# A change to a kernel

A Trainium2 kernel in Tile. Each change is traced through the code before it is run; then its result is given, and at the end why.

## The reference

~~~python
import math
import jax, jax.numpy as jnp
from jax import lax
import numpy as np
D_MODEL = 1024
BATCH = 1
SEQ = 512
DEPTH = 1
CHUNK = 64
LEFT_CHUNKS = 8
BAND = LEFT_CHUNKS + 1
N_HEADS = 16
HEAD_DIM = 64
D_ATTN = N_HEADS * HEAD_DIM
MAX_REL = 128
D_RNN = D_MODEL
N_RG_BLOCKS = 16
RG_BLOCK = D_RNN // N_RG_BLOCKS
CONV_W = 4
RG_C = 8.0
D_FF = ((8 * D_MODEL // 3 + 255) // 256) * 256
IN_COLS = 3 * D_ATTN + 2 * D_RNN + 2 * D_MODEL
EPS = 1e-6
NEG_INF = -1e30
kernel_name = "hybrid_chunked_attn_rglru_gated_block"
def rmsnorm(x, g):
    xf = x.astype(jnp.float32)
    var = jnp.mean(xf * xf, axis=-1, keepdims=True)
    return (xf * lax.rsqrt(var + EPS) * g.astype(jnp.float32)).astype(x.dtype)
def rel_bias_band(table):
    i = jnp.arange(CHUNK)[:, None]
    m = jnp.arange(BAND * CHUNK)[None, :]
    dist = i - m + LEFT_CHUNKS * CHUNK
    idx = jnp.clip(dist, -MAX_REL, MAX_REL) + MAX_REL
    return table[:, idx]
def chunked_band_attention(q, k, v, rel_table):
    B, S, _ = q.shape
    nc = S // CHUNK
    q = q.reshape(B, nc, CHUNK, N_HEADS, HEAD_DIM)
    k = k.reshape(B, nc, CHUNK, N_HEADS, HEAD_DIM)
    v = v.reshape(B, nc, CHUNK, N_HEADS, HEAD_DIM)
    pad = jnp.zeros((B, LEFT_CHUNKS, CHUNK, N_HEADS, HEAD_DIM), k.dtype)
    kp = jnp.concatenate([pad, k], axis=1)
    vp = jnp.concatenate([pad, v], axis=1)
    kb = jnp.concatenate([kp[:, j:j + nc] for j in range(BAND)], axis=2)
    vb = jnp.concatenate([vp[:, j:j + nc] for j in range(BAND)], axis=2)
    scale = 1.0 / math.sqrt(HEAD_DIM)
    s = jnp.einsum('bnqhd,bnkhd->bhnqk', q, kb).astype(jnp.float32) * scale
    s = s + rel_bias_band(rel_table).astype(jnp.float32)[None, :, None, :, :]
    key_chunk = jnp.arange(nc)[:, None] - LEFT_CHUNKS + (jnp.arange(BAND * CHUNK)[None, :] // CHUNK)
    valid = key_chunk >= 0
    s = jnp.where(valid[None, None, :, None, :], s, NEG_INF)
    p = jax.nn.softmax(s, axis=-1).astype(v.dtype)
    o = jnp.einsum('bhnqk,bnkhd->bnqhd', p, vb)
    return o.reshape(B, S, D_ATTN)
def causal_depthwise_conv(x, w, b):
    S = x.shape[1]
    xp = jnp.pad(x, ((0, 0), (CONV_W - 1, 0), (0, 0)))
    y = sum(xp[:, j:j + S] * w[j] for j in range(CONV_W))
    return y + b
def rg_lru(x, w_r, b_r, w_i, b_i, lam):
    B, S, D = x.shape
    xb = x.reshape(B, S, N_RG_BLOCKS, RG_BLOCK)
    r = jax.nn.sigmoid(jnp.einsum('bsnd,nde->bsne', xb, w_r).reshape(B, S, D) + b_r)
    i = jax.nn.sigmoid(jnp.einsum('bsnd,nde->bsne', xb, w_i).reshape(B, S, D) + b_i)
    log_a = -RG_C * r.astype(jnp.float32) * jax.nn.softplus(-lam.astype(jnp.float32))
    a = jnp.exp(log_a)
    mult = jnp.sqrt(-jnp.expm1(2.0 * log_a))
    bx = mult * (i * x).astype(jnp.float32)
    def combine(left, right):
        a1, b1 = left
        a2, b2 = right
        return a1 * a2, a2 * b1 + b2
    _, h = lax.associative_scan(combine, (a, bx), axis=1)
    return h.astype(x.dtype)
def setup_inputs(seed: int = 0) -> dict:
    key = jax.random.key(seed)
    ks = jax.random.split(key, 20)
    L = DEPTH
    def nrm(k, shape, fan_in):
        return jax.random.normal(k, shape, jnp.float32) * (fan_in ** -0.5)
    x = jax.random.normal(ks[0], (BATCH, SEQ, D_MODEL), jnp.float32)
    norm_mix_g = 1.0 + 0.05 * jax.random.normal(ks[1], (L, D_MODEL), jnp.float32)
    w_in = nrm(ks[2], (L, D_MODEL, IN_COLS), D_MODEL)
    b_merge = 0.01 * jax.random.normal(ks[3], (L, 2 * D_MODEL), jnp.float32)
    rel_table = 0.5 * jax.random.normal(ks[4], (L, N_HEADS, 2 * MAX_REL + 1), jnp.float32)
    w_attn_out = nrm(ks[5], (L, D_ATTN, D_MODEL), D_ATTN)
    conv_w = nrm(ks[6], (L, CONV_W, D_RNN), CONV_W)
    conv_b = 0.01 * jax.random.normal(ks[7], (L, D_RNN), jnp.float32)
    w_rg_r = nrm(ks[8], (L, N_RG_BLOCKS, RG_BLOCK, RG_BLOCK), RG_BLOCK)
    b_rg_r = 0.01 * jax.random.normal(ks[9], (L, D_RNN), jnp.float32)
    w_rg_i = nrm(ks[10], (L, N_RG_BLOCKS, RG_BLOCK, RG_BLOCK), RG_BLOCK)
    b_rg_i = 0.01 * jax.random.normal(ks[11], (L, D_RNN), jnp.float32)
    u = jax.random.uniform(ks[12], (L, D_RNN), jnp.float32, 0.9, 0.999)
    a0 = u ** (1.0 / RG_C)
    rg_lambda = jnp.log(a0) - jnp.log1p(-a0)
    w_rnn_out = nrm(ks[13], (L, D_RNN, D_MODEL), D_RNN)
    w_o = nrm(ks[14], (L, D_MODEL, D_MODEL), D_MODEL)
    norm_ffn_g = 1.0 + 0.05 * jax.random.normal(ks[15], (L, D_MODEL), jnp.float32)
    w_ffn_in = nrm(ks[16], (L, D_MODEL, 2 * D_FF), D_MODEL)
    w_ffn_out = nrm(ks[17], (L, D_FF, D_MODEL), D_FF)
    final_norm_g = 1.0 + 0.05 * jax.random.normal(ks[18], (D_MODEL,), jnp.float32)
    return {"x": x, "norm_mix_g": norm_mix_g, "w_in": w_in, "b_merge": b_merge,
            "rel_table": rel_table, "w_attn_out": w_attn_out, "conv_w": conv_w,
            "conv_b": conv_b, "w_rg_r": w_rg_r, "b_rg_r": b_rg_r, "w_rg_i": w_rg_i,
            "b_rg_i": b_rg_i, "rg_lambda": rg_lambda, "w_rnn_out": w_rnn_out, "w_o": w_o,
            "norm_ffn_g": norm_ffn_g, "w_ffn_in": w_ffn_in, "w_ffn_out": w_ffn_out,
            "final_norm_g": final_norm_g}
def reference(x, norm_mix_g, w_in, b_merge, rel_table, w_attn_out, conv_w, conv_b,
              w_rg_r, b_rg_r, w_rg_i, b_rg_i, rg_lambda, w_rnn_out, w_o,
              norm_ffn_g, w_ffn_in, w_ffn_out, final_norm_g):
    h = x
    splits = [D_ATTN, 2 * D_ATTN, 3 * D_ATTN, 3 * D_ATTN + D_RNN,
              3 * D_ATTN + 2 * D_RNN, 3 * D_ATTN + 2 * D_RNN + D_MODEL]
    for l in range(DEPTH):
        xn = rmsnorm(h, norm_mix_g[l])
        u = jnp.einsum('bsd,de->bse', xn, w_in[l])
        q, k, v, xr, gr, ga, gb = jnp.split(u, splits, axis=-1)
        ya = chunked_band_attention(q, k, v, rel_table[l]) @ w_attn_out[l]
        xc = causal_depthwise_conv(xr, conv_w[l], conv_b[l])
        hr = rg_lru(xc, w_rg_r[l], b_rg_r[l], w_rg_i[l], b_rg_i[l], rg_lambda[l])
        yb = (hr * jax.nn.gelu(gr)) @ w_rnn_out[l]
        gates = jax.nn.sigmoid(jnp.concatenate([ga, gb], axis=-1) + b_merge[l])
        g_a, g_b = jnp.split(gates, 2, axis=-1)
        h = h + (g_a * ya + g_b * yb) @ w_o[l]
        hn = rmsnorm(h, norm_ffn_g[l])
        gu = hn @ w_ffn_in[l]
        g, up = jnp.split(gu, 2, axis=-1)
        h = h + (jax.nn.silu(g) * up) @ w_ffn_out[l]
    return rmsnorm(h, final_norm_g)
_drawn_inputs = setup_inputs
def setup_inputs(seed=0):
    import zlib
    import numpy as np
    out = dict(_drawn_inputs(seed))
    spreads = {}
    factors = {'norm_mix_g': 2.9,
     'b_merge': 25.827,
     'conv_b': 3.199,
     'b_rg_r': 38.212,
     'b_rg_i': 34.542,
     'norm_ffn_g': 4.39}
    for name, (base, spread) in spreads.items():
        noise = np.random.default_rng([zlib.crc32(name.encode()), seed]).standard_normal(out[name].shape)
        drawn = base * np.exp(spread * noise) if base else spread * noise
        out[name] = __import__('jax').numpy.asarray(drawn.astype(out[name].dtype))
    for name, factor in factors.items():
        out[name] = (out[name] * factor).astype(out[name].dtype)
    return out
~~~

## The kernel

This version passes the check below. Parts that the changes do not touch are left out, as marked.

~~~python
from contextlib import ExitStack
import concourse.bass as bass
import concourse.tile as tile
from concourse import mybir
from concourse._compat import with_exitstack
from concourse.masks import make_identity
F32 = mybir.dt.float32
F32R = mybir.dt.float32r
AF = mybir.ActivationFunctionType
ALU = mybir.AluOpType
PSUM = bass.MemoryType.PSUM
P = 128
D = 1024
S = 512
# ... lines 15 to 28 left out
CW = 256
# ... lines 30 to 32 left out
def block_kernel(ctx: ExitStack, tc: tile.TileContext, x, norm_mix_g, w_in, b_merge, rel_table,
                 w_attn_out, conv_w, conv_b, w_rg_r, b_rg_r, w_rg_i, b_rg_i, rg_lambda,
                 w_rnn_out, w_o, norm_ffn_g, w_ffn_in, w_ffn_out, final_norm_g, out):
    nc = tc.nc
    pe, dve, act, pool, sp = nc.tensor, nc.vector, nc.scalar, nc.gpsimd, nc.sync
    def pool_of(name, bufs=1, side="left"):
        return tc.tile_pool(name=name, bufs=bufs, side=side, reuse_waits="tile")
    def opened(name, bufs=1, side="left"):
# ... lines 41 to 46 left out
    wp = ctx.enter_context(pool_of("wp", 2))
    tg_ = ctx.enter_context(pool_of("tg", 2))
# ... lines 49 to 56 left out
    def f(ap):
        return ap.bitcast(F32)
# ... lines 59 to 64 left out
    def split(hi, lo, src):
        act.activation(hi, src, AF.Copy)
        dve.tensor_sub(lo, src, f(hi))
    def split_pair(o, src):
        split(o[:, 0], o[:, 1], src)
    def cols(src, col, width=CW):
# ... lines 71 to 73 left out
    def plan(name, *parts, rows=0, kts=KT):
        index[name] = len(chunks)
        chunks.append((name, parts, rows, kts))
# ... lines 77 to 85 left out
    v_kinds = ("w11", "t1", "t2", "w22", "t3", "w21", "t4")
# ... lines 87 to 90 left out
    for kind in v_kinds:
# ... lines 92 to 98 left out
    o_kinds = ("w11", "w21", "t1", "t2", "w22", "t3", "t4")
    for kind in o_kinds:
        plan(f"o_{kind}")
    f_units = [f"f{w}{n}" for n in range(3) for w in "gu"]
    f_first = ("w11", "w21", "t4", "t1", "t2", "w22", "t3")
    for unit in f_units:
        for kind in f_first if unit == f_units[0] else v_kinds:
            plan(f"{unit}_{kind}")
    plain, paired = list(range(N_PLAIN)), list(range(N_PLAIN, FT // 2))
    def plan_out(cc, i):
        plan(f"fo{cc}_{i}", cols(w_ffn_out, cc * S, S), rows=2 * i * P, kts=2)
    def plan_block(kind, i):
        plan(f"{kind}_{i}", rows=2 * i * P)
# ... lines 112 to 117 left out
    for kind in ("t3b", "t4"):
# ... lines 119 to 123 left out
    whole, every = slice(0, CW), slice(0, S)
    raws = {}
    extra = {}
    def load(name, k):
        _, parts, rows, kts = chunks[index[name]]
        wide = sum(width for *_, width in parts)
        n = min(4 * CW // wide, kts - k)
        at = rows + k * P
        raw = wp.tile([P, n, wide], F32, tag="raw", bufs=3, name=f"raw_{name}_{k}")
        to = 0
        for src, col, width in parts:
            sp.dma_start(out=raw[:, :, to:to + width],
                         in_=src[at:at + n * P, col:col + width].rearrange("(k p) e -> p k e", p=P))
            to += width
        raws[name, k] = raw
    barrier = ["o_w11"]
    spare = [None]
    out_count = [0]
    out_room = [None]
    def out_home(name):
        n = out_count[0] = out_count[0] + 1
        pl, bufs = (wp, 4) if n % 7 in (1, 2, 3, 4) else (out_room[0], 3)
        return pl.tile([P, 2, 2, S], F32R, tag="whl", bufs=bufs, name=f"whl_{name}")
    lows = []
    def high_first(hi, lo, src):
        act.activation(hi, src, AF.Copy)
        lows.append(lambda: dve.tensor_sub(lo, src, f(hi)))
    def low_parts(n=0):
# ... lines 152 to 175 stand in the diff
        if kind == "t4":
            hl = spare[0].tile([P, 2, S], F32R, tag="act", bufs=13, name=f"whl_{name}")
        else:
            hl = out_home(name)
        if kind == "t4":
            if i not in t4_raw:
                raw = wp.tile([P, 2, S], F32, tag="raw", bufs=3, name=f"raw_{name}")
                for n, i_ in enumerate(paired[i - paired[0]:][:2]):
                    sp.dma_start(out=raw[:, n], in_=out_kept[i_][1, :, 0:S])
                    t4_raw[i_] = raw[:, n]
            raw = t4_raw[i]
        else:
            raw = wp.tile([P, 2, S], F32, tag="raw", bufs=3, name=f"raw_{name}")
        if kind == "t12":
            sp.dma_start(out=raw[:], in_=out_kept[i][:, :, S:].rearrange("c p n -> p c n"))
        elif kind == "t3b":
            sp.dma_start(out=raw[:, 0], in_=out_kept[i][0, :, 0:S])
            sp.dma_start(out=raw[:, 1], in_=w_ffn_out[rows + P:rows + 2 * P, S:])
        else:
            low_parts()
            high_first(hl[:, 0], hl[:, 1], raw)
            return lambda part, k, at=every: hl[:, part, at]
        low_parts()
        high_first(hl[:, 0], hl[:, 1], raw[:])
        return lambda part, k, at=every: hl[:, part, k, at]
    v_t1, v_t2 = [], []
    def v_raw(kind, kh, half, u):
        raw = wp.tile([P, 2, S], F32, tag="raw", bufs=3, name=f"raw_v_{kind}_{kh}{half}{u}")
        at = kh * S + u * CW
        for n, gr in enumerate(v_groups[half]):
            sp.dma_start(out=raw[:, :, n * CW:(n + 1) * CW],
                         in_=w_in[at:at + CW, C_V + gr * CW:C_V + (gr + 1) * CW].rearrange("(k p) e -> p k e", p=P))
        return raw[:]
    def v_weight_sums(u):
        b11, b12, b22 = v_raw("t", 0, 0, u), v_raw("t", 0, 1, u), v_raw("t", 1, 1, u)
        t1, t2 = (aw.tile([P, 2, S], F32, tag="v", bufs=4, name=f"v_t{n}_{u}")[:] for n in (1, 2))
        dve.tensor_sub(t1, b12, b11)
        dve.tensor_sub(t2, b22, t1)
        v_t1.append(t1)
        v_t2.append(t2)
    def v_weights(kind):
        hl = [wp.tile([P, 2, 2, S], F32R, tag="whl", bufs=4, name=f"whl_v_{kind}_{u}") for u in range(2)]
        for u in range(2):
            if kind == "t1":
                src = v_t1[u]
            elif kind in ("t2", "t4"):
                src = v_t2[u]
            elif kind == "t3":
                src = v_raw(kind, 0, 0, u)
                tc.keep_in_program_order(dve.tensor_sub(src, v_t2[u], src))
            else:
                src = v_raw(kind, int(kind[1]) - 1, int(kind[2]) - 1, u)
                if kind == "w21":
# ... lines 229 to 233 left out
    def kept_block(dst, w, kh, half, u):
        at = kh * S + u * CW
        sp.dma_start(out=dst, in_={"o": w_o, "f": w_ffn_in}[w][at:at + CW, half * S:half * S + S].rearrange("(k p) e -> p k e", p=P))
    def sums_kept(pl, w, u):
        tiles = [pl.tile([P, 2, S], F32R, tag=f"b{n}", name=f"{w}_b{n}_{u}")[:] for n in range(4)]
        b11, b12, b21, b22 = (f(b) for b in tiles)
        for n, b in enumerate((b11, b12, b21, b22)):
# ... lines 241 to 245 left out
        for n, b in ((1, b12), (2, b22), (3, b11)):
            if (w, n) in kept_sums:
                sp.dma_start(out=kept_sums[w, n][u], in_=b.rearrange("p k e -> p (k e)"))
        for n, hi, lo in ((3, tiles[1], tiles[0]), (4, tiles[3], tiles[2])):
            if (w, n) not in kept_parts:
                continue
            act.activation(hi, f(lo), AF.Copy)
            dve.tensor_sub(lo, f(lo), f(hi))
            for part, o in enumerate((hi, lo)):
                sp.dma_start(out=kept_parts[w, n][u][:, part * D:(part + 1) * D], in_=f(o).rearrange("p k e -> p (k e)"))
    o_room = []
    def kept_weights(w, kind):
        if (w, kind) == ("f", "t4"):
            hl = [[sums_room.tile([P, 2, S], F32R, tag=f"t{1 + u}{part}", bufs=1, name=f"whl_f_t4_{u}{part}") for part in range(2)]
                  for u in range(2)]
            for u in range(2):
                for part in range(2):
                    ins = sp.dma_start(out=f(hl[u][part][:]).rearrange("p k e -> p (k e)"), in_=kept_parts[w, 4][u][:, part * D:(part + 1) * D])
# ... lines 264 to 266 left out
        pl, bufs = (o_room[0], 2) if w == "o" and kind in ("w11", "t2", "t4") else (wp, 4)
        hl = [pl.tile([P, 2, 2, S], F32R, tag="whl", bufs=bufs, name=f"whl_{w}_{kind}_{u}") for u in range(2)]
        for u in range(2):
            if kind[0] == "t" and (w, int(kind[1])) in kept_parts:
                sp.dma_start(out=f(hl[u][:]).rearrange("p a k e -> p (a k e)"), in_=kept_parts[w, int(kind[1])][u])
                continue
            raw = wp.tile([P, 2, S], F32, tag="raw", bufs=3, name=f"raw_{w}_{kind}_{u}")
            if kind[0] == "w":
                kept_block(raw[:], w, int(kind[1]) - 1, int(kind[2]) - 1, u)
            else:
                sp.dma_start(out=raw[:].rearrange("p k e -> p (k e)"), in_=kept_sums[w, int(kind[1])][u])
            split(hl[u][:, 0], hl[u][:, 1], raw[:])
# ... lines 279 to 282 left out
    def f_raw(unit, kind, kh, side, u):
        wide = f_side(unit)
        f_loads[0] += 1
        pl, bufs = (room[0], 1) if f_loads[0] % 4 == 0 and room else (wp, 3)
        raw = pl.tile([P, 2, S], F32, tag="raw", bufs=bufs, name=f"raw_{unit}_{kind}_{kh}{side}{u}")
        at, col = kh * S + u * CW, "gu".index(unit[1]) * DFF + int(unit[2]) * 2 * S + side * wide
        sp.dma_start(out=raw[:, :, 0:wide], in_=w_ffn_in[at:at + CW, col:col + wide].rearrange("(k p) e -> p k e", p=P))
        return raw[:, :, 0:wide]
# ... lines 291 to 293 left out
    def f_weights(unit, kind):
        hl = [wp.tile([P, 2, 2, S], F32R, tag="whl", bufs=4, name=f"whl_{unit}_{kind}_{u}")[:, :, :, 0:f_side(unit)]
              for u in range(2)]
        srcs = []
        for u in range(2):
            if kind in ("t1", "t4"):
                src = f_sums[1 if kind == "t1" else 2, u]
            elif kind == "t2":
                tc.keep_in_program_order(f_sum(unit, 2, u, f_raw(unit, kind, 1, 1, u), f_sums[1, u]))
                src = f_sums[2, u]
            elif kind == "t3":
# ... lines 305 to 308 left out
            if kind == "w11":
                tc.keep_in_program_order(f_sum(unit, 1, u, f_raw(unit, kind, 0, 1, u), src))
            if kind == "w21":
                dve.tensor_sub(f_sums[2, u], src, f_sums[2, u])
            if kind in ("w11", "w21"):
                split(hl[u][:, 0], hl[u][:, 1], src)
            else:
                srcs.append(src)
        for u, src in enumerate(srcs):
            split(hl[u][:, 0], hl[u][:, 1], src)
        return lambda part, k: hl[k // 2][:, part, k % 2]
    def prefetch(n):
        while len(made) < min(n, len(chunks), index.get(barrier[0], len(chunks))):
            name, parts, rows, kts = chunks[len(made)]
            if name[:2] == "v_":
                made.append(v_weights(name[2:]))
                continue
            if name[:2] == "o_" or name[:3] == f_units[0]:
                made.append(kept_weights(name[0], name.split("_")[1]))
                continue
            if name[:3] in f_units:
                made.append(f_weights(*name.split("_")))
                continue
            if not parts:
                made.append(out_sums(name, rows))
                continue
            tiles = []
            wide = sum(width for *_, width in parts)
            step = 4 * CW // wide
            for k in range(0, kts, step):
# ... lines 339 to 341 left out
                elif name[:2] == "fo":
                    hl = out_home(name)
                else:
                    hl = wp.tile([P, 2, n_, wide], F32R, tag="whl", bufs=4, name=f"whl_{name}_{k}")
                if (name, k) not in raws:
                    load(name, k)
                raw = raws.pop((name, k))
                low_parts()
                split(hl[:, 0], hl[:, 1], raw[:])
                tiles.append(hl)
            made.append(lambda part, k, at, tiles=tiles, step=step: tiles[k // step][:, part, k % step, at])
# ... lines 353 to 357 left out
    def project(o, whl, c, xs, lo=0, hi=S):
        n = len(xs)
        for k in range(n):
            at = slice(c * P, (c + 1) * P)
            mm3(o[:, lo:hi], whl(0, k, at), whl(1, k, at),
                xs[k][:, 0, lo:hi], xs[k][:, 1, lo:hi], k == 0, k == n - 1)
    xt = [nm.tile([P, D], F32, name=f"x{t}") for t in range(NT)]
    for t in range(2):
        sp.dma_start(out=xt[t][:], in_=x[t * P:(t + 1) * P, :])
    idle = tg_.tile([P, S], mybir.dt.bfloat16, tag="tg", name="idle")
    dve.memset(idle[:], 0.0)
    busy = ps.tile([P, S], F32, tag="mm", bufs=4, name="busy")
    for _ in range(16):
# ... lines 371 to 381 left out
    for t in range(2, NT):
        sp.dma_start(out=xt[t][:], in_=x[t * P:(t + 1) * P, :])
    load("gr0", 0)
    wrg_raw = nm.tile([P, 8, 2, 64], F32, name="wrg_raw")
    for n, w in enumerate((w_rg_r, w_rg_i)):
        pairs = w.rearrange("(t two) d e -> two d t e", two=2)
        sp.dma_start(out=wrg_raw[0:64, :, n, :], in_=pairs[0])
        sp.dma_start(out=wrg_raw[64:128, :, 1 - n, :], in_=pairs[1])
    vr = nm.tile([NV, P], F32, name="vr")
    pool.dma_start(out=vr[V_CW:V_CW + 32, :], in_=conv_w.rearrange("w (t p) -> (w t) p", p=P))
    for at, vec, n in ((V_CB, conv_b, 8), (V_BR, b_rg_r, 8), (V_LAM, rg_lambda, 8), (V_BM, b_merge, 16),
                       (V_GF, norm_ffn_g, 8)):
        pool.dma_start(out=vr[at:at + n, :], in_=vec.rearrange("(t p) -> t p", p=P))
    for n in range(2):
        pool.dma_start(out=vr[V_BI:V_BI + 8, (1 - n) * 64:(1 - n) * 64 + 64],
                       in_=b_rg_i.rearrange("(t two p) -> two t p", two=2, p=64)[n])
# ... lines 398 to 405 left out
    def norm_half(pl, src, ssq, g, dst, half, name, whole_of, then=None, between=None, order=(0, 2, 4, 6), banks=None):
        xs = []
        for i in range(2):
            t = 2 * half + i
            rs = rstd(ssq[t], f"{name}{t}")
            xsc = pl.tile([P, D], F32, tag="xs", bufs=2, name=f"xs_{name}{t}")
            dve.tensor_scalar(xsc[:], src[t][:], rs[:, 0:1], None, ALU.mult)
            xs.append(xsc)
        if then:
            act.activation(warm[:], rs[:], then)
        for jp in order:
            if between:
                between(jp)
            pts = (banks(jp) if banks else
                   [ps.tile([P, 256], F32, tag=tag, bufs=2, name=f"pt_{name}{half}_{jp + j}") for j, tag in enumerate("ts")])
# ... lines 421 to 433 left out
    def features(pl, tag, name):
        t = pl.tile([P, KT, 2, S], F32R, tag=tag, name=name)
# ... lines 436 to 480 left out
    low, high = slice(0, S), slice(S, D)
    def junk_of(pl, tag, bufs, name):
        return pl.tile([P, D], F32, tag=tag, bufs=bufs, name=f"junk_{name}")
# ... lines 484 to 499 left out
    def scaled_rows(half, i, xs, rs, at, eng=None):
# ... lines 501 to 527 left out
    def chunk_in_parts(name):
        tiles = [wp.tile([P, 2, 4, CW], F32R, tag="whl", bufs=4, name=f"whl_{name}_{k}") for k in (0, 4)]
        def part(k, n, eng):
            if (name, k - k % 4) not in raws:
                load(name, k - k % 4)
            at = slice(k % 4, k % 4 + n)
            hi, lo, src = tiles[k // 4][:, 0, at], tiles[k // 4][:, 1, at], raws[name, k - k % 4][:, at]
            act.activation(hi, src, AF.Copy)
            eng.tensor_sub(lo, src, f(hi))
            if at.stop == 4:
                raws.pop((name, k - k % 4))
        made.append(lambda part_, k, at: tiles[k // 4][:, part_, k % 4, at])
        return part
    first = {}
    def first_half(name, ks):
# ... lines 543 to 545 left out
        for k in ks:
            for c in range(2):
                at = slice(c * P, (c + 1) * P)
# ... lines 549 to 552 left out
    def gate_weights():
        raw = wrg_raw[:].rearrange("p t a e -> p t (a e)")
        act.activation(wrg[:, 0], raw, AF.Copy)
        pool.tensor_sub(wrg[:, 1], raw, f(wrg[:, 0]))
    with tc.manual_schedule(engines={mybir.EngineType.Activation, mybir.EngineType.DVE, mybir.EngineType.Pool}):
# ... lines 558 to 592 left out
    def bias_tile(h):
# ... lines 594 to 596 left out
        sp.dma_start(out=b[:], in_=band)
# ... lines 598 to 601 left out
    ob_stack, obp = opened("ob", 1)
# ... lines 603 to 633 left out
    def rnn_gate_products(j, xch, tag):
        pos = [ps.tile([P, S], F32, tag=tag, bufs=4 if tag == "mm" else 2, name=f"rg{j}_{n}") for n in range(2)]
        for n, (wp_, xp) in enumerate(((0, 0), (1, 0), (0, 1))):
            for po, rows in zip(pos, (slice(0, HD), slice(HD, P))):
                ins = pe.matmul(po[:], wrg[rows, wp_, j], xch[rows, xp], start=n == 0, stop=n == 2)
# ... lines 639 to 641 left out
    def rnn_gates(j, xc, pos, g):
        gates = []
        for n in range(2):
            gt = rw.tile([P, S], F32, tag=f"gt{n}", bufs=(2, 3)[n], name=f"gt{j}_{n}")
            for blk, po in enumerate(pos):
# ... lines 647 to 649 left out
            gates.append(gt)
        tr, ti = gates
        if j % 2 == 0:
            u_pairs.append(rw.tile([P, 2, S], F32, tag="u", bufs=2, name=f"u{j}"))
# ... lines 654 to 662 left out
    def rnn_scan(j, u, a, ti, g):
# ... lines 664 to 666 left out
        if j % 2 == 0:
            rnn_pairs.append(rnp.tile([P, 2, 2, S], F32R, tag="big", bufs=4, name=f"rnn{j}"))
# ... lines 669 to 675 left out
    def gates_of(j):
        pos = [rnn_gate_products(j + c, conv[j + c][1], ("s", "mm")[c]) for c in range(2)]
        for c in range(2):
            xc, _, g = conv.pop(j + c)
            held.append(rnn_gates(j + c, xc, pos[c], g))
        act.activation(u_pairs[-1][:], u_pairs[-1][:], AF.Sqrt, scale=-1.0)
        while held:
            rnn.append(rnn_scan(*held.pop(0)))
# ... lines 684 to 705 left out
    with tc.manual_schedule(engines={mybir.EngineType.Activation, mybir.EngineType.DVE}):
        po = [tile_of("xr0", c, ahead=0) for c in range(2)]
        xc = [conv_in(0, po[0])]
        conv_taps(0, po[0], xc[0])
        prefetch(index["ga0"] + 1)
        xc.append(conv_in(1, po[1]))
        xch = [conv_out(0, xc[0])]
        conv_taps(1, po[1], xc[1])
        po = [tile_of("gr0", c, ahead=0) for c in range(2)]
        g = [gelu_in(0, po[0])]
        xch.append(conv_out(1, xc[1]))
        g.append(gelu_in(1, po[1]))
        prefetch(index["gb0"] + 1)
        for c in range(2):
            gelu_out(g[c], po[c])
            conv[c] = xc[c], xch[c], g[c]
    for j in range(0, KT, 2):
        if j:
            for c in range(2):
                conv[j + c] = rnn_conv(j + c, tile_of(f"xr{j}", c, ahead=2))
        for c in range(2):
            if j:
                po = tile_of(f"gr{j}", c, "t")
                conv[j + c] += (rnn_gelu(j + c, po),)
        if j:
            gates_of(j)
        for w in range(j // 4, 2):
            for c in range(2):
                gate(w, j + c)
            if j == w == 0:
# ... lines 736 to 742 stand in the diff
    def blocks(ap):
        return ap.rearrange("p (b i) -> p b i", i=P)
    def backwards(ap):
        return blocks(ap)[:, :, ::-1]
    def halves(e):
        own, other = slice(e * HD, e * HD + HD), slice(HD - e * HD, 2 * HD - e * HD)
        return own, other
    qk = {}
    def qk_pool(pr):
        return aw if pr % 2 else qkp
    def q_tile(pr):
        po = mm_tile(f"po_q{pr}")
        project(po, weights(f"qk{pr}"), 0, xnT)
        q = qk_pool(pr).tile([P, 2, S], F32R, tag="qk", bufs=3, name=f"q{pr}")
        for e in range(2):
            own, other = halves(e)
            src = backwards(po[own, :])
            act.activation(blocks(q[own, e]), src, AF.Copy, scale=0.125)
            dve.scalar_tensor_tensor(blocks(q[other, e]), src, 0.125, blocks(f(q[own, e])), ALU.mult, ALU.subtract)
        qk[pr] = [q]
    def k_tile(pr):
        po = mm_tile(f"po_k{pr}")
        project(po, weights(f"qk{pr}"), 1, xnT)
        kh = qk_pool(pr).tile([P, 2, S], F32R, tag="qk", bufs=3, name=f"kh{pr}")
        kl = qk_pool(pr).tile([P, 2, S], F32R, tag="qk", bufs=3, name=f"kl{pr}")
        for e in range(2):
            own, other = halves(e)
            act.activation(kh[own, e], po[own, :], AF.Copy)
            dve.tensor_sub(kl[own, e], po[own, :], f(kh[own, e]))
            act.activation(kh[other, e], po[own, :], AF.Copy)
# ... lines 773 to 780 stand in the diff
    rw2_stack.close()
    rw_stack.close()
    aw2_stack, aw2 = opened("aw2", 2)
    aw_stack, aw = opened("aw", 2, "right")
    vs = {}
    def x_block(half, kh, part):
        return xn_all[:, 4 * kh:4 * kh + 4, part, half * 256:half * 256 + 256]
    def x_sums():
        s, s3 = (zp.tile([P, 4, 256], F32, tag="late", bufs=2, name=f"v_s{n}")[:] for n in (1, 3))
        out = {}
        def parted(key, src):
            pl, tag = (aw, "v") if key == "s4" else (aw2, "pt")
            hi, lo = (pl.tile([P, 4, 256], F32R, tag=tag, bufs=4, name=f"v_{key}{n}") for n in "hl")
            split(hi[:], lo[:], src)
            out[key] = hi, lo
        def chain(dst, first_, *rest):
            (op, one, two) = first_
            tc.keep_in_program_order(op(dst, one, two))
            for op, one in rest:
                op(dst, dst, one)
        add, sub = dve.tensor_add, dve.tensor_sub
        chain(s, (add, x_block(1, 0, 0), x_block(1, 1, 0)), (add, x_block(1, 0, 1)), (add, x_block(1, 1, 1)))
        parted("s1", s)
        chain(s, (sub, s, x_block(0, 0, 0)), (sub, x_block(0, 0, 1)))
        parted("s2", s)
        chain(s3, (sub, x_block(0, 0, 0), x_block(1, 0, 0)), (add, x_block(0, 0, 1)), (sub, x_block(1, 0, 1)))
        chain(s, (sub, x_block(0, 1, 0), s), (add, x_block(0, 1, 1)))
        return out, parted, s, s3
    def v_pairs(gr, half):
        if gr in v_groups[0]:
            o = aw.tile([P, 2, S], F32R, tag="v", bufs=4, name=f"v{gr}_{half}")[:]
        elif gr == v_groups[1][0]:
# ... lines 813 to 818 left out
    def v_all(sums):
# ... lines 820 to 822 left out
        def product(banks, kind, rows, start):
            w = weights(f"v_{kind}")
            for a in range(2):
                for k in range(4):
                    if isinstance(rows, str):
                        hi, lo = (o[:, k, a * P:(a + 1) * P] for o in out[rows])
                    else:
                        hi, lo = (x_block(*rows, part)[:, k, a * P:(a + 1) * P] for part in range(2))
                    mm3(banks[a][:], hi, lo, w(0, k), w(1, k), start and k == 0, k == 3, parts=True)
# ... lines 832 to 834 left out
        def given(half, side, src):
            for a in range(2):
                for n, gr in enumerate(v_groups[side]):
                    v = vs[gr][2 * half + a]
                    split(v[:, :, 0::3], v[:, :, 1:3], src(a)[:, n * CW:(n + 1) * CW].rearrange("p (a b d) -> p a b d", a=2, b=2))
# ... lines 840 to 845 left out
        product(x_, "w11", (0, 0), True)
        keeps = [rnp.tile([P, 2, 2, S], F32, tag="big", bufs=4, name=f"v_keep{n}") for n in range(2)]
        v_big.append(rnp.tile([P, 2, 2, S], F32R, tag="big", bufs=4, name="v_big"))
        x1, x2, z1 = keeps[0][:, 0], keeps[0][:, 1], keeps[1][:, 0]
        keep(x1, x_)
        product(z_, "t1", "s1", True)
        keep(z1, z_)
        parted("s4", s)
        product(x_, "t2", "s2", False)
        keep(x2, x_)
        parted("s3", s3)
        product(z_, "w22", "s4", False)
# ... lines 858 to 860 left out
        product(y_, "w21", (0, 1), True)
        summed(x1, y_, 0, 0)
        product(x_, "t4", (1, 1), False)
# ... lines 864 to 894 left out
    def transposed(h, prob):
        pp = [aw2.tile([P, 2, S], F32R, tag="pt", bufs=4, name=f"pp{h}_{i}") for i in range(3)]
        for i, kbs in enumerate(((0,), (1,), (2, 3))):
# ... lines 898 to 904 left out
        return pp
    aT = []
    aT_pairs = []
    oacc = []
    def weigh(h, pp):
        pr, e = divmod(h, 2)
        own, other = halves(e)
        if e == 0:
            oacc.append(tg_.tile([P, S], F32, tag="tg", name=f"oacc{pr}"))
        acc = oacc[pr]
        po = mm_tile(f"o{h}")
        for kb in range(NT):
            i, lo, n = ((0, 0, 512), (1, 0, 384), (2, 0, 256), (2, 256, 128))[kb]
            st = vs[pr // 2][kb][:, pr % 2, 2 * e:2 * e + 2].rearrange("p a d -> p (a d)")
            for part in range(2):
                pe.matmul(po[:, S - n:S], st, pp[i][:, part, lo:lo + n], start=kb == 0 and part == 0, stop=kb == NT - 1 and part == 1)
        act.activation(acc[own, :], po[other, :], AF.Copy)
        dve.tensor_add(acc[own, :], po[own, :], acc[own, :])
        if e == 1:
            if pr % 2 == 0:
                aT_pairs.append(rnp.tile([P, 2, 2, S], F32R, tag="big", bufs=4, name=f"aT{pr}"))
            o = aT_pairs[-1][:, pr % 2]
            split(blocks(o[:, 0]), blocks(o[:, 1]), backwards(acc[:]))
            aT.append(o)
    def fill(h):
        if h >= 12:
            if h % 2 == 0:
# ... lines 932 to 942 stand in the diff
    probs = {}
    for j in range(KT):
        if j in (4, 6):
            probs[j // 2 - 2] = scores(j // 2 - 2)
        po = mm_tile(f"po_yb{j}")
        project(po, weights(f"yb{j - j % 2}"), j % 2, rnn)
        if j in (3, 5):
            v_weight_sums(j // 2 - 1)
        dve.scalar_tensor_tensor(zB[j], zB[j], 1.0, po[:], ALU.add, ALU.mult)
    with tc.manual_schedule(engines={mybir.EngineType.PE}):
        v_all(sums)
        for h in range(HEADS):
            pp = transposed(h, probs.pop(h))
            fill(h)
# ... lines 957 to 963 stand in the diff
    ow_stack, owp = opened("ow")
    barrier[0] = "fo0_3"
    m_all, mT = features(xnp, "xn", "mT")
    ms_all, msT = features(msp, "ms", "ms")
    o_room.append(owp)
    low_, high_ = slice(0, 256), slice(256, S)
    for j in range(KT):
        py = mm_tile(f"po_ya{j}")
        project(py, weights(f"ya{j - j % 2}", 2 if j >= 4 else 1), j % 2, aT)
        dve.scalar_tensor_tensor(ta[j], ta[j], 1.0, py[:], ALU.add, ALU.mult)
        dve.tensor_add(ta[j], ta[j], zB[j])
        at = low_ if j < 4 else every
        split(mT[j][:, 0, at], mT[j][:, 1, at], ta[j][:, at])
        if j < 4:
            s3 = tg_.tile([P, 256], F32, tag="tg", name=f"ms3_{j}")
            dve.tensor_sub(s3[:], ta[j][:, low_], ta[j][:, high_])
            split(msT[j][:, 0, high_], msT[j][:, 1, high_], s3[:])
        else:
            i = j - 4
            dve.tensor_add(ta[j][:, high_], ta[i][:, high_], ta[j][:, high_])
            dve.tensor_sub(ta[i][:, low_], ta[j][:, high_], ta[i][:, low_])
# ... lines 985 to 991 stand in the diff
    hp = ctx.enter_context(pool_of("h", 1, "right"))
    sums_room = ctx.enter_context(pool_of("sums", 1, "right"))
    hn_stack, hnp = opened("hnT", 1, "right")
    ht = [hp.tile([P, D], F32, name=f"h{t}") for t in range(NT)]
    for t in range(NT):
        act.dma_start(out=ht[t][:], in_=x[t * P:(t + 1) * P, :])
    x32_stack, x32p = opened("x32", 1, "right")
    bl = {(kh, half): hnp.tile([P, 2, 4, 256], F32R, name=f"hn{kh}{half}") for kh, half in ((0, 0), (1, 0), (1, 1))}
    x32 = [x32p.tile([P, 2, S], F32, name=f"x32_{i}") for i in range(4)]
    def f_at(k, half):
        return x32[k // 2][:, k % 2, half * 256:half * 256 + 256]
    def hn_at(k, part, half):
        return bl[k // 4, half][:, part, k % 4] if (k // 4, half) in bl else None
    hsq = []
    m_rows = {"x11": (m_all, 0, 0), "x12": (m_all, 1, 0), "x21": (m_all, 0, 1), "x22": (m_all, 1, 1),
              "s1": (ms_all, 1, 1), "s2": (ms_all, 0, 0), "s3": (ms_all, 0, 1), "s4": (ms_all, 1, 0)}
    q2 = [cp.tile([P, 2], F32, name=f"hsq2_{t}") for t in range(NT)]
    def o_product(banks, kind, rows, start):
        w = weights(f"o_{kind}", 2)
        src, kh, half = m_rows[rows]
        for a in range(2):
            toks = slice(half * 256 + a * P, half * 256 + (a + 1) * P)
            for k in range(4):
                mm3(banks[a][:], src[:, 4 * kh + k, 0, toks], src[:, 4 * kh + k, 1, toks], w(0, k), w(1, k),
                    start and k == 0, k == 3, parts=True)
    def o_add(banks, half, cc, last=False):
        for a in range(2):
# ... lines 1019 to 1023 left out
            if last:
                junk = tg_.tile([P, S], F32, tag="tg", name=f"hj{t}_{cc}")
                act.activation(junk[:], hs, AF.Square, accum_out=q2[t][:, cc:cc + 1])
    def o_rows(half):
        for a in range(2):
# ... lines 1029 to 1031 left out
            hsq.append(q[:])
    ox, oz = ([mm_tile(f"o_{n}{a}") for a in range(2)] for n in "xz")
    oy = [mm_tile(f"o_y{a}", "t") for a in range(2)]
    def o_last_rows(jp):
        if jp == 4:
            o_product(ox, "t4", "x22", False)
# ... lines 1038 to 1040 left out
    in_order.enter_context(tc.manual_schedule(engines={mybir.EngineType.PE}))
    o_product(ox, "w11", "x11", True)
    o_add(ox, 0, 0)
    o_product(oy, "w21", "x12", True)
    o_add(oy, 0, 0, True)
    o_product(oz, "t1", "s1", True)
    o_add(oz, 1, 1)
    tc.keep_in_program_order(act.activation(warm[:], eps_t[:], AF.Sqrt))
    o_product(ox, "t2", "s2", False)
    o_add(ox, 0, 1)
    o_product(oz, "w22", "s4", False)
# ... lines 1052 to 1068 left out
    f_rows = {"w11": (0, 0), "w21": (1, 0), "t4": (1, 1), "t1": "s1", "t2": "s2", "w22": "s4", "t3": "s3"}
    def f_product(banks, unit, kind, start, ahead=1, of=(0, 1), ks=range(4)):
        w = weights(f"{unit}_{kind}", ahead)
        rows = f_rows[kind]
        src = bt[rows] if isinstance(rows, str) else bl[rows]
        for a in of:
            at = slice(a * P, (a + 1) * P)
            for k in ks:
                mm3(banks[a], src[:, 0, k, at], src[:, 1, k, at], w(0, k), w(1, k), start and k == 0, k == 3, parts=True)
    def f_banks(unit, name, tag="mm"):
        return [mm_tile(f"{unit}_{name}{a}", tag)[:, 0:f_side(unit)] for a in range(2)]
    def f_keep(pl, unit, name, **kw):
        t = pl.tile([P, 2, S], F32, name=f"keep_{unit}_{name}", **kw)
# ... lines 1082 to 1085 left out
    def gated(unit, half, side, banks, keep=None):
        for a in range(2):
            o = sg[2 * half + a, side]
            if unit[1] == "g":
# ... lines 1090 to 1092 left out
                if unit == f_units[0] and half == side == a == 0:
                    tc.keep_in_program_order(ins)
            else:
                if keep:
                    dve.tensor_add(keep[a], banks[a], keep[a])
                (pool if keep and (unit != f_units[-1] or side) else dve).tensor_mul(o, o, keep[a] if keep else banks[a])
# ... lines 1099 to 1107 left out
    def turn(n=2):
        for _ in range(min(n, len(turns))):
            turns.pop(0)()
# ... lines 1111 to 1117 left out
    def first_products(jp):
        n = (4, 6, 0, 2).index(jp)
        if n:
            f_product(fy, "fg0", "w21", True, of=((n - 1) // 2,), ks=((0, 1), (2, 3))[(n - 1) % 2])
    def turned_in(jp):
        return fz if jp in (6, 2) else [mm_tile(f"pt_ffn1_{jp + j}", "s") for j in range(2)]
    f_product(fx, "fg0", "w11", True)
    kept(x1, fx)
    norm_half(x32p, ht, hsq, gf, hn_at, 1, "ffn", f_at, None, first_products, (4, 6, 0, 2), turned_in)
    f_product(fy, "fg0", "w21", True, of=(1,), ks=(2, 3))
# ... lines 1128 to 1140 left out
    f_product(fz, "fg0", "t4", True)
    kept(y4, fz)
    x_sum("s2", dve.tensor_sub, lambda i: own_half("s1", i), lambda i: of_x(0, 0, i))
    x_sum("s4", dve.tensor_sub, lambda i: of_x(1, 0, i), lambda i: own_half("s2", i))
    x_sum("s3", dve.tensor_sub, lambda i: of_x(0, 0, i), lambda i: of_x(0, 1, i))
    x32_stack.close()
    sc_stack, sc = opened("sc", 3, "right")
    room.append(sc)
    fz = f_banks("fg0", "t", "t")
    f_product(fz, "fg0", "t1", True)
    kept(z1, fz)
    f_product(fx, "fg0", "t2", False)
    kept(x2, fx)
    f_product(fz, "fg0", "w22", False)
    gated("fg0", 0, 1, fz, x2)
    f_product(fx, "fg0", "t3", False)
    gated("fg0", 1, 1, fx, z1)
    gated("fg0", 1, 0, fx, y4)
    actT = {}
    def split_act(i):
        o = act2[i]
        if i == 0:
            hi = acp.tile([P, 2, S], F32R, tag="act", bufs=13, name=f"act_hi{i}")
        else:
            hi = sums_room.tile([P, 2, S], F32R, tag=("t10", "t11", "t20", "t21")[i - 1], bufs=1, name=f"act_hi{i}")
        lo = acp.tile([P, 2, S], F32R, tag="act", bufs=13, name=f"act_lo{i}")
        act.activation(hi[:], o[:], AF.Copy)
# ... lines 1168 to 1173 stand in the diff
            sg = {(t, side): sc.tile([P, S], F32, tag="sg", bufs=8, name=f"sg{n}_{t}{side}")[:, 0:f_side(unit)]
                  for t in range(NT) for side in range(2)}
            fx = f_banks(unit, "x")
            fz = f_banks(unit, "z")
        else:
            fz = f_banks(unit, "z")
            fx = f_banks(unit, "x")
        if last:
            for i in range(8, FT // 2):
                act_tile(i)
# ... lines 1184 to 1200 stand in the diff
        f_product(fx, unit, "t3", False)
        gated(unit, 1, 1, fx, z1)
# ... lines 1203 to 1210 stand in the diff
    in_order.close()
    osq = [cp.tile([P, 4], F32, name=f"osq{t}") for t in range(NT)]
    left, right_ = {}, {}
    spare_tags = ["t10", "t11", "t20", "t21"][N_PLAIN - 1:]
    ohp = []
    def pair_tile(i, name):
        if spare_tags:
            return sums_room.tile([P, 2, 2, 256], F32R, tag=spare_tags.pop(), bufs=1, name=f"{name}{i}")
        return ohp[0].tile([P, 2, 2, 256], F32R, tag="act", bufs=PAIR_TILES, name=f"{name}{i}")
    def a_first(i):
        o, left[i] = act2[i], pair_tile(i, "left")
        split(left[i][:, :, 0], left[i][:, :, 1], o[:, :, 0:256])
    def a_sums(i):
        o, right_[i] = act2[i], pair_tile(i, "right")
        s = tg_.tile([P, 2, 256], F32, tag="tg", name=f"s_{i}")
        a11, a12, a21, a22 = (o[:, c, t * 256:t * 256 + 256] for t in range(2) for c in range(2))
        dve.tensor_add(s[:, 1], a21, a22)
        dve.tensor_sub(s[:, 0], s[:, 1], a11)
        dve.tensor_sub(a11, a11, a21)
        dve.tensor_sub(a12, a12, s[:, 0])
        split(right_[i][:, :, 0], right_[i][:, :, 1], s[:])
    def a_second(i):
        split(left[i][:, :, 0], left[i][:, :, 1], act2[i][:, :, 0:256])
    def a_last(i):
        split(right_[i][:, 0, 0], right_[i][:, 0, 1], act2[i][:, 1, 256:])
    def out_pair(o, t, i, w, start=False, at=every):
        for c in range(2):
            toks = slice(t * P, (t + 1) * P)
            mm3(o, actT[2 * i + c][0][:, toks], actT[2 * i + c][1][:, toks], w(0, c, at), w(1, c, at),
                start and c == 0, False, parts=True)
    def out_block(o, lhs, which, a, w, k, start, at=every):
        toks = slice(a * P, (a + 1) * P)
        mm3(o, lhs[:, which, 0, toks], lhs[:, which, 1, toks], w(0, k, at), w(1, k, at), start, False, parts=True)
    def h_add(cc, t, po, at=every):
        hs = ht[t][:, cc * S + at.start:cc * S + at.stop]
        dve.tensor_add(hs, po, hs)
    def h_sum(cc, t, po, i, at=every):
        hs = ht[t][:, cc * S + at.start:cc * S + at.stop]
        dve.tensor_add(hs, po, hs)
        junk = tg_.tile([P, S], F32, tag="tg", name=f"oj{t}_{i}")
        act.activation(junk[:, at], hs, AF.Square, accum_out=osq[t][:, i:i + 1])
    scaled = {}
    def h_scale(cc, t, at=every):
        if t not in scaled:
            scaled[t] = ohp[0].tile([P, D], F32, tag="act", bufs=PAIR_TILES, name=f"hg{t}")
        n = slice(cc * S + at.start, cc * S + at.stop)
        dve.tensor_mul(scaled[t][:, n], ht[t][:, n], g_fin[:, n])
    parts = {}
    def out_norm(t, i):
        part = cp.tile([P, 1], F32, tag="part", bufs=5, name=f"part{t}_{i}")
        dve.tensor_scalar(part[:], osq[t][:, i:i + 1], 1.0 / D, parts[t][:, 0:1] if i else EPS, ALU.mult, ALU.add)
        parts[t] = part
    def h_norm(t, i):
        o = scaled[t]
        sd = cp.tile([P, 1], F32, tag="sd", bufs=4, name=f"osd{t}")
        act.activation(sd[:], osq[t][:, i:i + 1], AF.Sqrt, bias=parts[t][:], scale=1.0 / D)
        rs = cp.tile([P, 1], F32, tag="rs", bufs=4, name=f"ors{t}")
        dve.reciprocal(rs[:], sd[:])
        act.activation(o[:, 0:384], o[:, 0:384], AF.Copy, scale=rs[:, 0:1])
        dve.tensor_scalar(o[:, 384:], o[:, 384:], rs[:, 0:1], None, ALU.mult)
        sp.dma_start(out=out[t * P:(t + 1) * P, 384:], in_=o[:, 384:])
        act.dma_start(out=out[t * P:(t + 1) * P, 0:384], in_=o[:, 0:384])
    def bank(tag, name):
        return ps.tile([P, S], F32, tag=tag, bufs=4 if tag == "mm" else 2, name=name)
# ... lines 1275 to 1281 stand in the diff
        for i in plain:
            w = weights(f"fo0_{i}", 3)
            for t in range(NT):
                out_pair(po[t][:], t, i, w, i == 0)
            if i + 2 in plain:
                split_act(i + 2)
            if i == 0:
                turn(3)
                sc_stack.close()
                bt_stack.close()
                hn_stack.close()
                ohp.append(ctx.enter_context(pool_of("act_hi", 1, "right")))
                out_room[0] = ctx.enter_context(pool_of("out", 1, "right"))
                barrier[0] = None
            else:
                for _ in range(2):
                    spread(firsts, 1)
                    spread(sums, 1)
                spread(firsts, 1)
        pq = [bank("s", f"p_out{a}") for a in range(2)]
        last_pairs = paired[-3:]
        def two_sided(one, two, then=None):
            held_ = []
            for n, i in enumerate(paired):
                one(n, i)
                if i in last_pairs:
                    held_.append(lambda n=n, i=i: two(n, i))
                else:
                    two(n, i)
# ... lines 1311 to 1359 left out
        if plain[:-2]:
            h_add(1, 3, po[3][:, CW:S], slice(CW, S))
# ... lines 1362 to 1390 left out
        pieces = [*((t, every) for t in range(3)), (3, slice(0, CW)), (3, slice(CW, S))]
        last = bank("t", "po_last")
        for n, (t, at) in enumerate(pieces):
            o = po[t][:, at] if n < 4 else last[:, 0:CW]
# ... lines 1395 to 1408 left out
_INS = ["x", "norm_mix_g", "w_in", "b_merge", "rel_table", "w_attn_out", "conv_w", "conv_b", "w_rg_r", "b_rg_r",
        "w_rg_i", "b_rg_i", "rg_lambda", "w_rnn_out", "w_o", "norm_ffn_g", "w_ffn_in", "w_ffn_out", "final_norm_g"]
def kernel(**inputs):
# ... lines 1412 to 1416 left out
    for name in _INS:
# ... lines 1418 to 1421 left out
        args.append(nc.dram_tensor(f"in_{name}_dram", a.shape, mybir.dt.from_np(a.dtype), kind="ExternalInput").ap())
    args.append(nc.dram_tensor("out_0_dram", (S, D), F32, kind="ExternalOutput").ap())
# ... lines 1424 to 1427 left out
~~~

## The check

Each version is built for the chip and then run in the instruction-level simulator with its race detector on. The run must end, and the outputs must be finite and agree with the reference within bounds. A version can fail by a data race, a semaphore race, a deadlock, NaN or inf, wrong values, a read of memory that it has not written, or a refusal by the build. The simulator fills memory that was never written with NaN and refuses most reads of bytes that still belong to an earlier tile. Tile gives a tile its slot at its first write; tiles of one tag take their slots in the order in which the code first writes them, while other ready work may be reordered; a deadlock over slots is found when the kernel is built. The race detector takes semaphore waits and drains, with what follows from them, as order. Queue order serves between TensorE's matmuls and transposes, except in the row-tile case below; on another engine it does not order a compute instruction's write after an earlier compute instruction's read, whatever the distance. It also counts as data races, when nothing orders them, two engines on one PSUM bank and 32-partition quadrant, reads included; two matmuls from different row tiles of one tiling mode into one bank and quadrant; and two Pool instructions in which different Q7 cores both read or both write the same 16 partitions, the cores being counted from each operand's start partition. A wait on an engine's compute instruction covers its earlier compute instructions. Most reads of SBUF or PSUM bytes last written under another tensor's name are refused, padding included.

## Change 1, to the kernel above

~~~diff
--- before.py
+++ after.py
@@ -152,24 +152,32 @@
         while len(lows) > n:
             lows.pop(0)()
     out_kept = {i: dr.tile([2, P, D], F32, name=f"out_t{i}") for i in paired}
-    out_raw, t4_raw = {}, {}
+    out_raw, t4_raw = [], {}
     to_keep = list(paired)
-    def out_blocks(pl=None, tags=("raw", "raw"), bufs=3):
-        i = to_keep.pop(0)
-        out_raw[i] = [(pl or wp).tile([P, 2, S], F32R, tag=tag, bufs=bufs, name=f"raw_out{i}_{n}")[:] for n, tag in enumerate(tags)]
-        out_raw[i] = [f(raw) for raw in out_raw[i]]
-        for n, raw in enumerate(out_raw[i]):
-            at = (2 * i + n) * P
-            sp.dma_start(out=raw, in_=w_ffn_out[at:at + P, :].rearrange("p (c n) -> p c n", c=2))
+    def out_blocks(tiles, i, at=every):
+        for n, raw in enumerate(tiles):
+            rows = (2 * i + n) * P
+            sp.dma_start(out=raw, in_=w_ffn_out[rows:rows + P, :].rearrange("p (c n) -> p c n", c=2)[:, :, at])
+        out_raw.append((tiles, i, at))
     def out_sums_kept():
-        i = next(iter(out_raw))
-        one, two = out_raw.pop(i)
+        (one, two), i, at = out_raw.pop(0)
         tc.keep_in_program_order(dve.tensor_sub(one[:, 1], one[:, 1], one[:, 0]))
         dve.tensor_sub(two[:, 1], two[:, 1], one[:, 1])
         dve.tensor_sub(one[:, 0], two[:, 1], one[:, 0])
         dve.tensor_sub(two[:, 0], two[:, 0], two[:, 1])
         for n, raw in enumerate((one, two)):
-            sp.dma_start(out=out_kept[i][n], in_=raw.rearrange("p c n -> p (c n)"))
+            sp.dma_start(out=out_kept[i][n].rearrange("p (c n) -> p c n", c=2)[:, :, at], in_=raw)
+    halves_left = []
+    def out_half():
+        if out_raw:
+            out_sums_kept()
+        elif halves_left or to_keep:
+            if not halves_left:
+                i = to_keep.pop(0)
+                halves_left.extend((i, slice(lo, lo + CW)) for lo in (0, CW))
+            i, at = halves_left.pop(0)
+            tiles = [tg_.tile([P, 2, CW], F32, tag="tg", name=f"half_out{i}_{at.start}_{n}")[:] for n in range(2)]
+            out_blocks(tiles, i, at)
     def out_sums(name, rows):
         kind, i = name.split("_")
         i = int(i)
@@ -736,7 +744,7 @@
                 gates_of(j)
         if j in (0, 2):
             for tags in (("b0", "b1"), ("b2", "b3"))[j > 0:]:
-                out_blocks(obp, tags, 1)
+                out_blocks([f(obp.tile([P, 2, S], F32R, tag=tag, name=f"{tag}_out{j}")[:]) for tag in tags], to_keep.pop(0))
                 out_sums_kept()
         if j:
             sums_kept(obp, "oof"[j // 2 - 1], (0, 1, 0)[j // 2 - 1])
@@ -773,8 +781,6 @@
             pool.tensor_copy(kl[other, e], kl[own, e])
         qk[pr] += [kh, kl]
     q_tile(0)
-    out_blocks(obp, ("b2", "b3"), 1)
-    out_sums_kept()
     k_tile(0)
     sums_kept(obp, "f", 1)
     ob_stack.close()
@@ -932,11 +938,6 @@
                 z_tiles("a", (h - 8,))
             return gate(0, h - 8)
         (k_tile if h % 2 else q_tile)(2 + h // 2)
-    def kept_at(n, where):
-        if n in where and out_raw:
-            out_sums_kept()
-        if n + 1 in where and to_keep:
-            out_blocks()
     q_tile(1)
     k_tile(1)
     sums = x_sums()
@@ -957,7 +958,10 @@
             if h + 2 < HEADS:
                 probs[h + 2] = scores(h + 2)
             weigh(h, pp)
-            kept_at(h, (1, 9, 11, 13))
+            if h in (1,):
+                out_sums_kept()
+            if h + 1 in (1,):
+                out_blocks([wp.tile([P, 2, S], F32, tag="raw", bufs=3, name=f"raw_out{h}_{n}")[:] for n in range(2)], to_keep.pop(0))
     aw2_stack.close()
     aw_stack.close()
     ms_stack, msp = opened("ms")
@@ -985,7 +989,6 @@
             dve.tensor_sub(ta[j][:, low_], ta[j][:, low_], ta[i][:, low_])
             split_pair(msT[j], ta[j])
             split(msT[i][:, 0, low_], msT[i][:, 1, low_], ta[i][:, low_])
-        kept_at(j, ())
     z_stack.close()
     qk_stack.close()
     rnn_stack.close()
@@ -1168,6 +1171,9 @@
         (dve if i > 2 else pool).tensor_sub(lo[:], o[:], f(hi[:]))
         for c in range(2):
             actT[2 * i + c] = (hi[:, c], lo[:, c])
+    def spare_work(kind):
+        if unit in f_units[1:5] and kind in ("t1", "t2", "w21", "t4"):
+            out_half()
     for unit in f_units[1:]:
         n, last = int(unit[2]), unit == f_units[-1]
         if unit[1] == "g":
@@ -1184,17 +1190,21 @@
         x1, x2, z1 = (f_keep(sc, unit, n_, tag="keep", bufs=3) for n_ in ("x1", "x2", "z1"))
         f_product(fx, unit, "w11", True)
         kept(x1, fx)
+        spare_work("w11")
         turn()
         f_product(fz, unit, "t1", True)
         kept(z1, fz)
+        spare_work("t1")
         turn()
         f_product(fx, unit, "t2", False)
         kept(x2, fx)
+        spare_work("t2")
         turn()
         if last:
             split_act(0)
         f_product(fz, unit, "w22", False)
         gated(unit, 0, 1, fz, x2)
+        spare_work("w22")
         turn()
         if last:
             split_act(1)
@@ -1203,8 +1213,10 @@
         fy = f_banks(unit, "y", "t")
         f_product(fy, unit, "w21", True)
         gated(unit, 0, 0, fy, x1)
+        spare_work("w21")
         f_product(fx, unit, "t4", False, 2 if last else 1)
         gated(unit, 1, 0, fx)
+        spare_work("t4")
         if unit[1] == "u":
             turns += turns_of(n, sg)
     turn(3)
@@ -1275,7 +1287,7 @@
     def spread(todo, n):
         for _ in range(min(n, len(todo))):
             todo.pop(0)()
-    with tc.manual_schedule(engines={mybir.EngineType.PE, mybir.EngineType.DVE}):
+    with tc.manual_schedule(engines={mybir.EngineType.PE, mybir.EngineType.DVE, mybir.EngineType.Activation}):
         po = [bank("mm", f"po_out0_{t}") for t in range(NT)]
         firsts = [lambda i=i: a_first(i) for i in paired]
         sums = [lambda i=i: a_sums(i) for i in paired]
~~~

### Trace

1. Hunks in order.
 - `out_blocks` takes finished tiles and a column range; `out_raw` becomes a list; `out_half` is new, using `tg_` tag "tg".
 - In the rnn loop, tags b0–b3 of `obp` are built by the caller.
 - After `q_tile(0)`, one load and one sum on b2/b3 are removed.
 - `kept_at` is removed. For h of 0 and 1 an inline version uses `wp` tag "raw".
 - `kept_at(j, ())` is removed.
 - `spare_work` is added in the unit loop at t1, t2, w22, w21, t4, w11.
 - The final block's `manual_schedule` gains Activation.

2. Are all pairs still written to `out_kept` before they are read? The old code has 2 loads at j=0, 1 at j=2, 1 after `q_tile(0)`, and guarded loads at h=0, 8, 10, 12, so at most 8. As that code passes and every paired block is read, `paired` has at most 8 entries. D_FF is 2816, so FT is 22 and FT//2 is 11; with N_PLAIN at 3 there are exactly 8.
 The new code has 2 at j=0, 1 at j=2 (`[j > 0:]` leaves ("b2","b3")), and 1 at h=0. Four remain, which is 8 halves, and each half needs a load call and a sum call: 16 calls.

3. How often does `out_half` run? `f_units` is fg0, fu0, fg1, fu1, fg2, fu2, so `[1:5]` is fu0, fg1, fu1, fg2. Four kinds act in each (t1, t2, w21, t4), giving 16 calls. First trip, fu0: t1 pops the pair and loads columns 0:256, t2 sums and stores them, w21 loads 256:512, t4 sums and stores. A middle trip, fu1, does the third of these pairs. The last, fg2 t4, stores the second half of the last pair and leaves `out_raw`, `halves_left` and `to_keep` empty. The count is exact; with fewer pairs the guards make later calls do nothing.

4. Do the halves compute the right numbers? The sums are elementwise in n: b12−b11, b22−t1, t2−b11, b21−t2. Splitting n at 256 therefore changes no value. The source view is `[P,2,512][:, :, at]`, so [128,2,256], equal to the tile. The target `out_kept[i][n].rearrange(...)[:, :, at]` has the same shape, and columns 0:256 and 256:512 of both c cover all 1024. The later t12 read of `S:` sees c=1 of both halves. The t3b and t4 reads of `0:S` see c=0 of both. Every byte is stored under the same DRAM tile name, so Tile's dependencies order store before load.

5. Could prefetch emit a read of `out_kept` before its store in program order? The paired chunks lie beyond the f units and the plain `fo0` chunks. During fg2 the look-ahead is one or so chunk and reaches fu2 at most. The final store is in fg2, a whole unit before the end, so the reads follow it.

6. Space and slots of "tg". A half tile is 2×256×4 = 2048 bytes, equal to `oacc` ([P,512] F32, 2048), so the slot size does not grow. `bufs` is 2 and the two half tiles fill both. Does anything need a third slot between a load and its sum? Between t1 and t2 stand a `turn()`, `f_product` t2 and `kept(x2, fx)`; between w21 and t4 stand `f_product` t4 and `gated(unit, 1, 0, fx)`. The printed parts of these name no `tg` tag. The bodies behind `turns_of` and three lines of `gated` are left out. The visible release path is four DVE subtractions and two stores, none of whose data comes from PE.
 The next half's tiles wait for the previous stores, which are earlier in program order, so that chain runs forward.

7. DVE order. `keep_in_program_order` is on the first subtraction only; the inputs of the four subtractions come from two SP DMAs waiting on earlier tg releases. No later DVE instruction feeds those DMAs. The in-place `one[:, 1] -= one[:, 0]` reads and writes whole identical ranges, and not a shifted overlap, so the Trainium skill's warning on partially overlapping VectorE operands in two-port mode does not bite.

8. The rnn hunk. `f(obp.tile([P, 2, S], F32R, ...)[:])` is an AP bitcast as before. Names b0_out0 to b3_out0 and b2_out2, b3_out2 are distinct. `opened("ob", 1)` already has one buffer. Each load is followed at once by `out_sums_kept()`, so the list holds one entry. At removal after `q_tile(0)`, the following `sums_kept(obp, "f", 1)` writes its own tiles; no wait it relied on goes, since slot reuse is tracked per tile.

9. The h hunk. At h=0 two of three "raw" slots are taken, at h=1 `out_sums_kept()` frees them: the timing of the old `kept_at` with 1 in `where`. The check for h=1 precedes the load check, and the load runs only at h=0. The tiles are F32 [P,2,512], the size of other raw tiles.

10. Closures. `spare_work` reads `unit`, the loop variable current at the call. `every` is bound above `out_blocks`, so the default evaluates; `CW` and `tg_` exist. No `kept_at` call remains in the printed lines.

11. Activation in program order in the final block: can it make a cycle? PE and DVE were already ordered there. Each `split` is an Activation write followed at once by a DVE subtraction reading it, so DVE already read those hi parts in sequence. Freer before were `high_first`, `split_act(2)` (Pool lo), Squares and the final copies. For the `out_home` tiles made in the plain `fo0` loop there are 4 + 3 slots and a look-ahead of three, so a reused slot's matmuls stand earlier in the program. Squares read sums that DVE makes just before, and write tg junk.

12. Another case is t4, whose hi write needs an "act" slot of 13. If that slot were freed only by an Activation read written later, it would now hang. Before, only the lo, deferred to the next `low_parts()`, was held to DVE order, so the hi had more slack. The 11 act2 tiles, hi0 and lo0 together would fill the tag; act2[0], act2[1] and act2[2] free after `split_act(0)`, `split_act(1)` and `split_act(2)`, all in program order. Later t4 tiles follow from `a_last` order, whose calls are left out, so no failure can be shown.

13. Weighing: counts, shapes, names and store-before-read all close. The riskiest new access is the half store into `out_kept`, closed by the 16 calls of `f_units[1:5]`. A slot deadlock from Activation order at t4 is a leftover possibility. The forecast is a pass.

Verdict before the run: it passes the check (chance of passing: 75 in 100).

### Result

The version passed the check.

## Why change 1 passed

A near version produced NaN or inf:

~~~text
NonfiniteError: out_t10_99 has 131072 nan elements, 100%
~~~

From that version to this one:

~~~diff
--- before.py
+++ after.py
@@ -959,4 +959,8 @@
                 probs[h + 2] = scores(h + 2)
             weigh(h, pp)
+            if h in (1,):
+                out_sums_kept()
+            if h + 1 in (1,):
+                out_blocks([wp.tile([P, 2, S], F32, tag="raw", bufs=3, name=f"raw_out{h}_{n}")[:] for n in range(2)], to_keep.pop(0))
     aw2_stack.close()
     aw_stack.close()
~~~

The scratch `out_kept` must hold the sums of every entry of `paired` before the last matmul block reads them. The change splits that work: two pairs at j=0, one at j=2, one at h=0 and 1 (`if h + 1 in (1,)` loads, `if h in (1,)` sums), and the rest by `out_half()`.

`spare_work` calls it for `f_units[1:5]` at four kinds, so 16 times. Each 256-column half needs one load call and one sum call, so 16 calls store 8 halves, which is 4 pairs. With the h lines, 2 + 1 + 1 + 4 = 8 pairs.

The near version lacks exactly those four h lines. Then 3 pairs are stored early, 5 remain, and 16 calls store only 4. The last of `to_keep` is index 10, since FT//2 is 11, and the message names `out_t10`. Its 131072 elements, 100% NaN, equal 2 × 128 × 512, the shape of the read `out_kept[i][:, :, S:]`; that this read raised it is likely. No dependency is broken: the writer is never issued; the 16 calls run out with index 10 still in `to_keep`, and nothing checks that the list is empty. The rule comes from the code's counts; the message confirms it.

On a chip. No chip run of this version is shown, and a pass in the simulator leaves that open.

The trace in hindsight. The forecast was right. Steps 2 and 3 decided it: 2 + 1 + 1 pairs early, 4 left, 8 halves, 16 calls, and 4 units times 4 kinds gives 16. Recounted, this leaves no slack.



The value 3 for N_PLAIN was an assumption, as its line is left out; the near run supports it, because with 7 pairs the 16 calls would have covered all. Step 6 rested on left-out parts of `turns_of` and `gated`, and step 12 on unseen allocation of act2 tiles and unseen call order; the pass settles that the build finds no slot deadlock there.

To carry over. When work that fills a DRAM scratch buffer is spread over guarded calls in spare places, count the calls against the pieces times the calls each needs, early pieces included; surplus calls do nothing, and calls that run out too soon raise no error until the unwritten bytes are read.
